# A change to a kernel

A Trainium2 kernel in Tile. Each change is traced through the code before it is run; then its result is given, and at the end why.

## The inputs

From the reference program:

~~~python
D_MODEL = 1024
BATCH = 1
SEQ = 1024
DEPTH = 1
CHUNK = 64
Q_BLOCK = 128
EPS = 1e-6
DA_HEADS = 4
DA_HEAD_DIM = 64
DA_V_DIM = 2 * DA_HEAD_DIM
DA_WIDTH = DA_HEADS * DA_V_DIM
ALIBI_MAX = 8.0
RET_HEADS = 4
RET_QK_DIM = 64
RET_V_DIM = 128
RET_WIDTH = RET_HEADS * RET_V_DIM
MIX_WIDTH = DA_WIDTH + RET_WIDTH
DA_Q_COLS = DA_HEADS * 2 * DA_HEAD_DIM
DA_K_COLS = DA_HEADS * 2 * DA_HEAD_DIM
DA_V_COLS = DA_WIDTH
RET_Q_COLS = RET_HEADS * RET_QK_DIM
RET_K_COLS = RET_HEADS * RET_QK_DIM
RET_V_COLS = RET_WIDTH
RET_G_COLS = RET_WIDTH
IN_COLS = DA_Q_COLS + DA_K_COLS + DA_V_COLS + RET_Q_COLS + RET_K_COLS + RET_V_COLS + RET_G_COLS
MOE_GROUPS = 4
MOE_EXPERTS_PER_GROUP = 8
MOE_EXPERTS = MOE_GROUPS * MOE_EXPERTS_PER_GROUP
MOE_TOP_K = 2
MOE_HIDDEN = 512
MOE_BLOCK = 128
N_MIXERS = 4
D_FF = 4 * D_MODEL
RMS_EPS = 1e-6
CONV_KERNEL = 31
SHORT_CONV = 3
FOX_HEADS = 16
FOX_HEAD_DIM = D_MODEL // FOX_HEADS
GLA_HEADS = 4
GLA_DK = D_MODEL // 2
GLA_DV = D_MODEL
def setup_inputs(seed=0):
    out = dict(first_inputs(seed))
    for name, value in second_inputs(seed + 1).items():
        if name != "x":
            out[name + "_2"] = value
    return out
def setup_inputs(seed=0):
    import zlib
    import numpy as np
    out = dict(_drawn_inputs(seed))
    spreads = {}
    factors = {'da_lambda_q2': 8.0,
     'router_group_b': 4.538,
     'router_expert_b': 3.091,
     'a_b_in_2': 4.532,
     'a_ln_b_2': 5.151,
     'a_b_out_2': 3.086}
    for name, (base, spread) in spreads.items():
        noise = np.random.default_rng([zlib.crc32(name.encode()), seed]).standard_normal(out[name].shape)
        drawn = base * np.exp(spread * noise) if base else spread * noise
        out[name] = __import__('jax').numpy.asarray(drawn.astype(out[name].dtype))
    for name, factor in factors.items():
        out[name] = (out[name] * factor).astype(out[name].dtype)
    return out
~~~

## The kernel

This version passes the check below. Parts that the changes do not touch are left out, as marked.

~~~python
import math
from contextlib import ExitStack
import concourse.bass as bass
import concourse.tile as tile
from concourse import mybir
F32 = mybir.dt.float32
F32R = mybir.dt.float32r
BF16 = mybir.dt.bfloat16
I32 = mybir.dt.int32
AF = mybir.ActivationFunctionType
ALU = mybir.AluOpType
AX = mybir.AxisListType
PSUM = bass.MemoryType.PSUM
DRAM = bass.MemoryType.DRAM
S = 1024
D = 1024
# ... lines 17 to 29 left out
def split(nc, hi, lo, src):
    return nc.scalar.activation(hi, src, AF.Copy), nc.vector.tensor_tensor(lo, src, f32(hi), op=ALU.subtract)
def host_consts():
    import numpy as np
    p = np.arange(128)[:, None]
    ident = np.eye(128)
    k = np.arange(1024)[None, :] - 896
    dist = -np.abs(p - k).astype(np.float64)
    dist[(k // 64) > (p // 64)] = -1.0e30
    lg = np.log1p(-np.exp2(-5.0 - np.arange(4)))
    out = [ident, dist]
    cc = np.arange(RC)[None, :]
    for pr in range(2):
        for h in (2 * pr, 2 * pr + 1):
            for j in range(2):
                rel = cc - 128 * j - p
                out.append(np.where(rel >= 0, np.exp(lg[h] * np.maximum(rel, 0)), 0.0))
    for pr in range(2):
        hh = 2 * pr + (np.arange(128) // 64)
        for h in (2 * pr, 2 * pr + 1):
            out.append(np.exp(lg[h] * (cc + 1.0)))
        for j in range(2):
            out.append(np.exp(lg[hh][None, :] * (RC - 1.0 - 128 * j - p)))
    return np.ascontiguousarray(np.concatenate([np.broadcast_to(o, (128, o.shape[1])) for o in out], 1), dtype=np.float32)
T4 = 17
WP = 4
CM = 1.6
N0 = 15
NEED0 = 22.5
SH5 = 8
def rstd_col(nc, c, out, m, t):
    V = nc.vector
    V.tensor_scalar(t.bitcast(I32), m.bitcast(I32), 1, None, op0=ALU.logical_shift_right)
    V.tensor_scalar(out.bitcast(I32), t.bitcast(I32), -1, 0x5F3759DF, op0=ALU.mult, op1=ALU.add)
    for _ in range(3):
        V.tensor_tensor(t, out, out, op=ALU.mult)
        V.scalar_tensor_tensor(t, t, -0.5, m, op0=ALU.mult, op1=ALU.mult)
        V.scalar_tensor_tensor(out, t, 1.5, out, op0=ALU.add, op1=ALU.mult)
def pipe(gens, late=0):
    live, todo = [], list(gens)
    while live or todo:
        if todo:
            live.insert(late * len(live), todo.pop(0))
        for t in list(live):
            if next(t, 0) == 0:
                live.remove(t)
        yield
def order(tc, ins, after, sync=False):
    kind = mybir.DependencyClass.Sync if sync else mybir.DependencyClass.NoSync
    tc.add_manual_dep(ins.ins, after.ins.name, mybir.DependencyInfo(kind, mybir.DependencyReason.DATA), reason="order")
def pooler(tc, ctx):
    return lambda n, b, **k: ctx.enter_context(tc.tile_pool(name=n, bufs=b, reuse_waits="tile", **k))
def columns(c, tc, dst, rows, ps, tag):
    nc = tc.nc
    n = rows.shape[0]
    pt = ps.tile([128, 512], F32, tag=tag, name="pcol")
    nc.tensor.transpose(pt[:, 0:n], rows, c.ident[:n, :n])
    nc.vector.tensor_copy(dst, pt[:, 0:n])
def phase1a(c, tc, a, mixT):
    nc = tc.nc
    A, V = nc.scalar, nc.vector
    with ExitStack() as ctx:
        pool = pooler(tc, ctx)
        cst = pool("p1c", 1)
        whl = pool("whl", 2)
        ap = pool("ap", 2)
        cst2 = pool("p1d", 1)
        stg = pool("stg", 4)
        t4 = pool("t4", T4)
        sp = pool("sp", 2)
# ... lines 100 to 107 stand in the diff
        def big(name, dt=F32R):
            return t4.tile([128, S], dt, tag="t4", name=name)
        gcol = cst.tile([128, KT], F32, name="gcol")
        grow = cst.tile([KT, 128], F32, name="grow")
        nc.sync.dma_start(out=grow, in_=a["attn_norm_g"].rearrange("o (k p) -> (o k) p", p=128))
        xhl = [c.xw.tile([128, 2, S], F32R, tag="xw", name="xhl") for _ in range(KT)]
        loaded = []
        def load_x():
            for i in range(len(loaded), len(loaded) + 4):
                x = big("x", F32)
                nc.sync.dma_start(out=x, in_=a["x"][0, i * 128:(i + 1) * 128, :])
                loaded.append(x)
        load_x()
        units = []
        for h in range(4):
            units += [h, 4 + h, 8 + h]
        for p in range(2):
            units += [12 + p, 14 + p, 16 + 2 * p, 17 + 2 * p, 20 + 2 * p, 21 + 2 * p]
        W = {}
        def load_w(n):
            if n >= len(units) or n in W:
                return
            ct = units[n]
            st = stg.tile([128, KT, 128], F32, name="wst")
            nc.sync.dma_start(out=st, in_=a["w_in"][0][:, ct * 128:(ct + 1) * 128].rearrange("(k p) c -> p k c", p=128))
            wh = whl.tile([128, KT, 128], F32R, name="wh")
            wl = whl.tile([128, KT, 128], F32R, name="wl")
            split(nc, wh, wl, st)
            W[n] = wh, wl
        load_w(0)
        load_x()
        load_w(1)
        columns(c, tc, gcol, grow, ps, "mm")
        def normed(half):
            xs = loaded[4 * half:4 * half + 4]
            for x in xs:
                sq = sp.tile([128, D], F32, tag="cs1", name="sq")
                ms = sm.tile([128, 1], F32, name="ms")
                rs = sm.tile([128, 2], F32, name="rs")
                A.activation(sq, x, AF.Square, accum_out=ms)
                V.tensor_scalar(ms, ms, 1.0 / D, EPS, op0=ALU.mult, op1=ALU.add)
                rstd_col(nc, c, rs[:, 0:1], ms, rs[:, 1:2])
                V.tensor_scalar(x, x, rs[:, 0:1], None, op0=ALU.mult)
            for k in range(KT):
                pt = ps.tile([128, 512], F32, tag="mm", name="pt")
                for j in range(4):
                    nc.tensor.transpose(pt[:, j * 128:(j + 1) * 128], xs[j][:, k * 128:(k + 1) * 128], c.ident)
                o = slice(half * 512, half * 512 + 512)
                A.activation(xhl[k][:, 0, o], pt, AF.Copy, scale=gcol[:, k:k + 1])
                V.scalar_tensor_tensor(xhl[k][:, 1, o], pt, gcol[:, k:k + 1], f32(xhl[k][:, 0, o]),
                                       op0=ALU.mult, op1=ALU.subtract)
        normed(0)
        sg = cst.tile([128, 1], F32, name="sg")
        nc.sync.dma_start(out=sg, in_=a["da_subln_g"].rearrange("o p -> p o"))
        lams = sp.tile([128, 4, 64], F32, tag="cs0", bufs=4, name="lams")
        for i, n in enumerate(("q1", "k1", "q2", "k2")):
            ap_ = a["da_lambda_" + n]
            nc.sync.dma_start(out=lams[:, i], in_=bass.AP(tensor=ap_.tensor, offset=ap_.offset,
                                                          ap=[[0, 128], [1, 64]]))
        bias = cst.tile([128, 1024], F32, name="dist")
        nc.sync.dma_start(out=bias, in_=a["consts"][:, 128:1152])
        V.tensor_scalar(sg, sg, -0.8 * math.sqrt(2.0), None, op0=ALU.mult)
        lam = cst.tile([128, 4], F32, name="lam")
        for i in range(2):
            V.tensor_tensor_reduce(out=lams[:, 2 * i], in0=lams[:, 2 * i], in1=lams[:, 2 * i + 1], scale=1.0,
                                   scalar=0.0, op0=ALU.mult, op1=ALU.add, accum_out=lam[:, i:i + 1])
        A.activation(lam[:, 0:2], lam[:, 0:2], AF.Exp)
        V.tensor_tensor(lam[:, 2:3], lam[:, 0:1], lam[:, 1:2], op=ALU.subtract)
        V.tensor_scalar(lam[:, 3:4], lam[:, 2:3], 0.8 - 0.6 * math.exp(0.0), None, op0=ALU.add)
        lam = lam[:, 3:4]
        outs = []
        def load_out(n):
            while len(outs) < n:
                k = len(outs)
                st = stg.tile([128, KT, 128], F32, name="wst")
                nc.sync.dma_start(out=st.rearrange("p k c -> p (k c)"), in_=a["w_out"][0][k * 128:k * 128 + 128, :])
                outs.append(st)
        soon = []
        def flush():
            while soon:
                soon.pop(0)()
        def proj(first, evacs):
            load_w(first)
            halves_ = [(u, half) for u in range(len(evacs)) for half in range(2)]
            if first == 0:
                halves_[1:3] = halves_[2:0:-1]
            if first == 22:
                halves_.sort(key=lambda x: x[1])
                load_w(23)
                load_out(WP)
            for at, (u, half) in enumerate(halves_):
                n = first + u
                load_w(n + 1)
                if first == 0 and (u, half) == (0, 1):
                    normed(1)
                wh, wl = W[n]
                p = ps.tile([128, 512], F32, tag="mm", name="pp")
                o = slice(half * 512, half * 512 + 512)
                for k in range(KT):
                    mm3(nc, p, wh[:, k], wl[:, k], xhl[k][:, 0, o], xhl[k][:, 1, o], k == 0, k == KT - 1)
                    if k == 1:
                        flush()
                    if k % 2 == 1 and k < KT - 1:
                        yield first + 0.5 * at - 0.25
                evacs[u](p, half)
                yield first + 0.5 * at
        def head_norms(parts, gain, tables=None):
            pm = ps_s.tile([128, 2, 512], F32, tag="S", name="pm")
# ... lines 216 to 222 stand in the diff
            if tables:
                order(tc, ln, tables)
            A.activation(r, r, AF.Exp, scale=-0.5)
            V.tensor_tensor(t, r, r, op=ALU.mult)
            V.scalar_tensor_tensor(t, pm, EPS, t, op0=ALU.add, op1=ALU.mult)
            V.scalar_tensor_tensor(t, t, -1.5, r, op0=ALU.add, op1=ALU.mult)
            for z, (o, row, half) in enumerate(parts):
                gain(o, t[:, z], z)
                nc.gpsimd.dma_start(out=mixT[half][row * 128:(row + 1) * 128, :], in_=o)
        HALF = [slice(0, 512), slice(512, 1024)]
        def natural(vt, half, dst):
            pt = ps.tile([128, 4, 128], F32, tag="mm", name="pv")
            for j in range(4):
                nc.tensor.transpose(pt[:, j], vt[:, half * 512 + j * 128:half * 512 + (j + 1) * 128], c.ident)
            split(nc, dst[0], dst[1], pt)
        class DA:
            def __init__(s, h):
                s.h = h
            def evacs(s):
                s.Q0, s.Q1, s.K0, s.K1, s.L0, s.L1 = (big(n) for n in ("Q0", "Q1", "K0", "K1", "L0", "L1"))
                s.vh = t4.tile([128, 8, 128], F32R, tag="t4", name="vh")
                s.vl = t4.tile([128, 8, 128], F32R, tag="t4", name="vl")
                s.vt = big("vT", F32)
                sc = 0.125 / SLOPES[s.h]
                def evq(p, half):
                    o = slice(half * 512, half * 512 + 512)
                    A.activation(s.Q0[0:64, o], p[0:64], AF.Copy, scale=sc)
                    A.activation(s.Q1[64:128, o], p[64:128], AF.Copy, scale=sc)
                    V.scalar_tensor_tensor(s.Q0[64:128, o], p[0:64], sc, f32(s.Q0[0:64, o]),
                                           op0=ALU.mult, op1=ALU.subtract)
                    V.scalar_tensor_tensor(s.Q1[0:64, o], p[64:128], sc, f32(s.Q1[64:128, o]),
                                           op0=ALU.mult, op1=ALU.subtract)
                def evk(p, half):
                    o = slice(half * 512, half * 512 + 512)
                    A.activation(s.K0[0:64, o], p[0:64], AF.Copy)
                    A.activation(s.K1[64:128, o], p[64:128], AF.Copy)
                    for r in (slice(0, 64), slice(64, 128)):
                        V.tensor_tensor(s.L0[r, o], p[0:64], f32(s.K0[0:64, o]), op=ALU.subtract)
                        V.tensor_tensor(s.L1[r, o], p[64:128], f32(s.K1[64:128, o]), op=ALU.subtract)
                    A.activation(s.K0[64:128, o], p[0:64], AF.Copy)
                    A.activation(s.K1[0:64, o], p[64:128], AF.Copy)
                def evv(p, half):
                    o = slice(half * 512, half * 512 + 512)
                    A.activation(s.vt[:, o], p, AF.Copy)
                    soon.append(lambda: natural(s.vt, half, [t[:, 4 * half:4 * half + 4] for t in (s.vh, s.vl)]))
                return [evq, evk, evv]
            def scores(s, i):
                h = s.h
                K = (i + 1) * 128
                qs = slice(i * 128, (i + 1) * 128)
                l = sm.tile([128, 4], F32, name="l")
                pr = []
                for m in range(2):
                    p = ps_s.tile([128, 1024], F32, tag="S", name="S")
                    Q, Kt, Lt = (s.Q0, s.K0, s.L0) if m == 0 else (s.Q1, s.K1, s.L1)
                    for k0 in range(0, K, 512):
                        n = min(512, max(256, K - k0))
                        nc.tensor.matmul(p[:, k0:k0 + n], lhsT=Q[:, qs], rhs=Kt[:, k0:k0 + n], start=True, stop=False)
                        nc.tensor.matmul(p[:, k0:k0 + n], lhsT=Q[:, qs], rhs=Lt[:, k0:k0 + n], start=False, stop=True)
                    e = sp.tile([128, 1024], F32, tag=f"cs{m}", name=f"s{m}", bufs=4 - 2 * m)
                    nm = sm.tile([128, 1], F32, name=f"nm{m}")
                    V.tensor_tensor_reduce(out=e[:, :K], in0=p[:, :K], in1=bias[:, 1024 - K:], scale=-SLOPES[h],
                                           scalar=3.0e38, op0=ALU.add, op1=ALU.min, accum_out=nm)
                    A.activation(e[:, :K], e[:, :K], AF.Exp, scale=-1.0, bias=nm, accum_out=l[:, m:m + 1])
# ... lines 287 to 298 left out
            def turn(s, b, kk):
                pt = ps.tile([128, 2, 256], F32, tag="mm", name="pa")
                for j in range(2):
                    kt = 2 * kk + j
                    for z in range(2):
                        nc.tensor.transpose(pt[:, j, z * 128:(z + 1) * 128], s.at[2 * b + z][:, kt * 128:(kt + 1) * 128], c.ident)
                ah = ap.tile([128, 2, 256], F32R, name="ah")
                al = ap.tile([128, 2, 256], F32R, name="al")
                split(nc, ah, al, pt)
                s.aT[b, kk] = ah, al
            def av(s, b, kk):
                if kk == 0:
                    s.po = ps.tile([128, 256], F32, tag="mm", name="po")
# ... lines 312 to 315 left out
                if kk == b:
                    A.activation(s.o[:, b * 256:(b + 1) * 256], s.po, AF.Copy)
            def steps(s):
# ... lines 319 to 324 left out
                for i in range(8):
# ... lines 326 to 328 left out
                    for _ in range(3):
# ... lines 330 to 335 left out
                def gain(o_, t, z):
                    V.scalar_tensor_tensor(o_, o_, sg, t, op0=ALU.mult, op1=ALU.mult)
                out.append((1.0, lambda: head_norms([(s.o[:, t], s.h, half) for half, t in enumerate(HALF)], gain)))
# ... lines 339 to 347 left out
        class RET:
            def __init__(s, pr):
                s.pr = pr
            def evacs(s):
# ... lines 352 to 363 left out
                def evq(p, half):
                    o = slice(half * 512, half * 512 + 512)
                    split(nc, s.qh[:, o], s.ql[:, o], p)
                def evk(p, half):
                    o = slice(half * 512, half * 512 + 512)
                    A.activation(s.kh[:, o], p, AF.Copy, scale=0.125)
                    V.scalar_tensor_tensor(s.kl[:, o], p, 0.125, f32(s.kh[:, o]), op0=ALU.mult, op1=ALU.subtract)
                    A.activation(s.kd[:, o], p, AF.Copy, scale=0.125)
                    def turn():
                        pt = ps.tile([128, 4, 128], F32, tag="mm", name="pk")
                        for j in range(4):
                            nc.tensor.transpose(pt[:, j], s.kd[:, half * 512 + j * 128:half * 512 + (j + 1) * 128], c.ident)
                        kn = sp.tile([128, 4, 128], F32, tag="cs1", name="kn")
                        V.tensor_tensor(kn.rearrange("p (n j) d -> p n j d", j=2), pt.rearrange("p (n j) d -> p n j d", j=2),
                                        kdec[:, None].to_broadcast([128, 2, 2, 128]), op=ALU.mult)
                        split(nc, s.kdh[:, 4 * half:4 * half + 4], s.kdl[:, 4 * half:4 * half + 4], kn)
                    soon.append(turn)
                def evv(z):
                    vt = big("vT", F32)
                    def ev(p, half):
                        o = slice(half * 512, half * 512 + 512)
                        A.activation(vt[:, o], p, AF.Copy)
# ... lines 386 to 395 left out
            def intra(s, n, z):
                cs = slice(n * RC, (n + 1) * RC)
                r = slice(64 * z, 64 * z + 64)
                p = ps.tile([128, 2, RC], F32, tag="mm", name="pS")
                for j in range(2):
                    kk = slice(n * RC + j * 128, n * RC + j * 128 + 128)
                    mm3(nc, p[:, j], s.kh[r, kk], s.kl[r, kk], s.qh[r, cs], s.ql[r, cs], True, True)
                t = sp.tile([128, 2, RC], F32, tag="cs0", bufs=4, name="rt")
# ... lines 404 to 406 left out
                split(nc, ah, al, t)
                s.a[z] = ah, al
            def outer(s, n, z):
                cs = slice(n * RC, (n + 1) * RC)
                r = slice(64 * z, 64 * z + 64)
                ah, al = s.a[z]
                po = ps.tile([128, 2, 256], F32, tag="mm", name="po")
# ... lines 414 to 422 left out
                else:
                    A.activation(s.o[z][:, cs], po[:, 0], AF.Copy)
            def state(s, n):
                pk = ps.tile([128, 2, 128], F32, tag="mm", name="pkv")
# ... lines 427 to 431 left out
                new = sm.tile([128, 128], F32, name="state", bufs=2)
                for z in range(2):
                    r = slice(64 * z, 64 * z + 64)
# ... lines 435 to 439 left out
                sh = sm.tile([128, 128], F32R, name="sth", bufs=2)
                sl = sm.tile([128, 128], F32R, name="stl", bufs=2)
                split(nc, sh, sl, new)
                s.new = [new, sh, sl]
            def steps(s):
# ... lines 445 to 451 left out
                for n in range(4):
# ... lines 453 to 456 left out
                    if n < 3:
                        out.append((0.7, lambda n=n: s.state(n)))
                        out.append((0.0, shift))
                return out
            def norms(s, half):
# ... lines 462 to 465 left out
                def gain(o_, t, z):
                    V.scalar_tensor_tensor(o_, o_, -math.sqrt(2.0), t, op0=ALU.mult, op1=ALU.mult)
                    V.tensor_tensor(o_, o_, s.g[z][:, ts], op=ALU.mult)
                head_norms([(s.o[z][:, ts], 4 + 2 * s.pr + z, half) for z in range(2)], gain, s.tables)
# ... lines 470 to 476 left out
        def all_proj():
            for n, e in zip(first, evacs):
# ... lines 479 to 494 left out
        for g, who in enumerate(da + ret):
# ... lines 496 to 500 left out
            total = sum(x for x, _ in st)
# ... lines 502 to 504 left out
            for f_n, (cost, f) in enumerate(st):
# ... lines 506 to 530 left out
        for k in range(KT):
            load_out(k + 1)
            c.wo.append(c.xw.tile([128, 2, D], F32R, tag="xw", name="wo"))
            c.out_splits.append(split(nc, c.wo[k][:, 0], c.wo[k][:, 1], outs[k].rearrange("p k c -> p (k c)")))
        ret[1].norms(1)
def setup(c, tc, const, a):
    nc = tc.nc
    c.ident = const.tile([128, 128], F32, name="ident")
    nc.sync.dma_start(out=c.ident, in_=a["consts"][:, 0:128])
# ... lines 540 to 553 left out
class Routing:
    def __init__(s, c, tc, pool, ps):
        s.c, s.tc, s.ps = c, tc, ps
        nc = tc.nc
        V = nc.vector
        rp = pool("rt", 1)
        s.rg = pool("rtg", 1)
        s.pt = pool("psrt", 1, space=PSUM).tile([CAP, 2, 32], F32, name="pt")
        T = lambda name, *sh, dt=F32: rp.tile([128, *sh], dt, name=name)
# ... lines 563 to 572 left out
        s.slot = T("slot", CAP)
        nc.gpsimd.iota(s.slot, pattern=[[1, CAP]], base=0, channel_multiplier=0, allow_small_or_imprecise_dtypes=True)
# ... lines 575 to 579 left out
    def group(s, g, L):
        c, nc = s.c, s.tc.nc
        V = nc.vector
        T = lambda name, *sh, dt=F32: s.rg.tile([128, *sh], dt, name=name)
# ... lines 584 to 592 left out
        V.tensor_reduce(out=gm, in_=G, axis=AX.X, op=ALU.max)
# ... lines 594 to 596 left out
        V.tensor_tensor(ge, G, gm[..., None].to_broadcast([128, 2, 4]), op=ALU.subtract)
        nc.scalar.activation(ge, ge, AF.Exp)
        pe = T("pe", 2, 4, 8)
        V.tensor_tensor(pe, E, ohg[..., None].to_broadcast([128, 2, 4, 8]), op=ALU.mult)
        e8 = T("e8", 2, 8)
        V.tensor_reduce(out=e8, in_=pe.rearrange("p t g e -> p t e g"), axis=AX.X, op=ALU.add)
        m = T("m12", 2, 2)
        oh = T("oh12", 2, 2, 8)
        V.tensor_reduce(out=m[:, 0], in_=e8, axis=AX.X, op=ALU.max)
        first_max(oh[:, 0], e8, 8, m[:, 0])
        V.scalar_tensor_tensor(e8, oh[:, 0], -BIG, e8, op0=ALU.mult, op1=ALU.add)
        V.tensor_reduce(out=m[:, 1], in_=e8, axis=AX.X, op=ALU.max)
# ... lines 609 to 616 left out
        cum = s.rg.tile([128, 3, 32], BF16, name="cum", bufs=2)
# ... lines 618 to 621 left out
        pr = s.ps.tile([128, 2, 32], F32, tag="mm", name="pr")
# ... lines 623 to 626 left out
            s.pc = s.ps.tile([128, 32], F32, tag="mm", name="pc")
            nc.tensor.matmul(s.pc, lhsT=s.oneb, rhs=s.cum, start=True, stop=True)
        yield
        gp = T("gp", 2)
        V.tensor_reduce(out=gp, in_=ge, axis=AX.X, op=ALU.add)
# ... lines 632 to 634 left out
        V.scalar_tensor_tensor(gp, x, 1.0, gp, op0=ALU.add, op1=ALU.mult)
        w = T("w", 2, 2)
        V.reciprocal(w[:, 0], gp)
        V.tensor_tensor(w[:, 1], w[:, 0], x, op=ALU.mult)
        P = T("P", 2, 2, 2, 32)
        for j in range(2):
            for z, v in enumerate((s.tok1[:, 2 * g:2 * g + 2], w[:, j])):
                V.tensor_tensor(P[:, j, z], M3[:, j], v[..., None].to_broadcast([128, 2, 32]), op=ALU.mult)
        rk = T("rk", 2, 2)
        pm = T("pm", 2, 2, 32)
        for j in range(2):
            V.tensor_tensor(pm[:, j], M3[:, j], pr, op=ALU.mult)
        V.tensor_reduce(out=rk, in_=pm, axis=AX.X, op=ALU.add)
# ... lines 648 to 659 left out
        for j in range(2):
            V.tensor_tensor(pm[:, j], M3[:, j], wo[:, j][..., None].to_broadcast([128, 2, 32]), op=ALU.mult)
        V.tensor_tensor(c.wov[:, 2 * g:2 * g + 2], pm[:, 0], pm[:, 1], op=ALU.add)
# ... lines 663 to 665 left out
        V = s.tc.nc.vector
# ... lines 667 to 676 left out
        V.tensor_reduce(out=c.count[:, 32:33], in_=s.pc, axis=AX.X, op=ALU.max)
def phase1b(c, tc, a, mixT, h1, xn2):
    nc = tc.nc
    A, V = nc.scalar, nc.vector
    with ExitStack() as ctx:
# ... lines 682 to 686 left out
        sm = pool("smb", 4)
# ... lines 688 to 692 left out
        def load(i):
            ts = slice(i * 128, i * 128 + 128)
            m = mxp.tile([128, KT, 128], F32, name="m")
            o = slice(i % 4 * 128, i % 4 * 128 + 128)
# ... lines 697 to 712 left out
        def tile_(i):
            ts = slice(i * 128, i * 128 + 128)
# ... lines 715 to 717 left out
            first = split(nc, mh, ml, m)
# ... lines 719 to 724 left out
            if i % 2 == 0:
                group[i // 2] = sm.tile([128, 2, 36], F32, name="L", bufs=2)
# ... lines 727 to 729 left out
            def out(n, k):
                if k == 0:
                    pw.append(psw.tile([128, 512], F32, tag="mm", name="pw"))
                ns = slice(n * 512, n * 512 + 512)
# ... lines 734 to 740 left out
            for q in range(2):
                pt = ps.tile([128, 4, 128], F32, tag="mm", name="px")
                for j in range(4):
                    nc.tensor.transpose(pt[:, j], x[:, (4 * q + j) * 128:(4 * q + j + 1) * 128], c.ident)
                A.activation(xt[:, 4 * q:4 * q + 4], pt, AF.Copy)
            nc.gpsimd.dma_start(out=h1[ts, :], in_=x)
            xn = xp.tile([128, KT, 128], F32, name="xn", bufs=1)
            ms = sm.tile([128, 1], F32, name="ms")
            rs = sm.tile([128, 2], F32, name="rs")
            A.activation(xn.rearrange("t j p -> t (j p)"), x, AF.Square, accum_out=ms)
            V.tensor_scalar(ms, ms, 1.0 / D, EPS, op0=ALU.mult, op1=ALU.add)
            rstd_col(nc, c, rs[:, 0:1], ms, rs[:, 1:2])
            V.scalar_tensor_tensor(xn.rearrange("t j p -> t p j"), x.rearrange("t (p j) -> t p j", j=KT),
                                   rs[:, 0:1], gb.rearrange("t (p j) -> t p j", j=KT),
                                   op0=ALU.mult, op1=ALU.mult)
            c.stored = nc.gpsimd.dma_start(out=xn2[ts, :], in_=xn.rearrange("t j p -> t (j p)"))
            pl = ps.tile([128, 36], F32, tag="mm", name="pl")
            for k in range(KT):
                nc.tensor.matmul(pl, lhsT=xt[:, k], rhs=wr[:, k], start=k == 0, stop=k == KT - 1)
            V.scalar_tensor_tensor(L[:, i % 2], pl, rs[:, 0:1], rb, op0=ALU.mult, op1=ALU.add)
# ... lines 761 to 764 left out
        for _ in pipe([tile_(i) for i in range(8)], LATE):
# ... lines 766 to 774 left out
    t = (c.hold if z in HOLD else c.raw if z < R1 else c.raw2).tile([128, 2048], F32, tag="raw", name="raw")
# ... lines 776 to 786 left out
class Parts:
    def __init__(s, c, tc, a, pool):
        s.c, s.tc, s.a, s.pool = c, tc, a, pool
        s.place = {m: 4 * n for n, m in enumerate(USE)}
# ... lines 791 to 802 left out
    def upto(s, n):
        nc, raws = s.tc.nc, s.c.raws
        while len(s.parts) < n:
# ... lines 806 to 811 left out
            s.acts.append(nc.scalar.activation(th, src, AF.Copy))
# ... lines 813 to 818 left out
def phase2(c, tc, parts, xn2, h1):
    nc = tc.nc
    with ExitStack() as ctx:
# ... lines 822 to 828 left out
        turned = {}
        def turn(e):
            xh = xtp.tile([128, KT, CAP], F32R, name="xth")
            xl = xtp.tile([128, KT, CAP], F32R, name="xtl")
            for q in range(2):
                pt = pst.tile([128, 4, CAP], F32, tag="t", name="pt")
                for j in range(4):
                    last = nc.tensor.transpose(pt[:, j], c.xg[e % XG][:CAP, (4 * q + j) * 128:(4 * q + j + 1) * 128], c.ident[:CAP, :CAP])
                split(nc, xh[:, 4 * q:4 * q + 4], xl[:, 4 * q:4 * q + 4], pt)
            turned[e] = xh, xl
            return last
        pg = {}
        def project(e, i, z):
            if z == 0:
                pg[e, i] = psg.tile([CAP, 512], F32, tag="g", name="pg")
            xh, xl = turned[e]
            for j in range(4):
# ... lines 846 to 848 left out
                f = slice(j % 2 * 512, j % 2 * 512 + 512)
# ... lines 850 to 853 left out
        def last(y, py):
            c.h0 = c.hold.tile([128, 2, D], F32, tag="raw", name="h0")
# ... lines 856 to 862 left out
            half = [slice(n * 512, n * 512 + 512) for n in range(2)]
            c.last = [nc.scalar.activation(y[:, o], py[n], AF.Copy, scale=c.sw[:, 31:32]) for n, o in enumerate(half)]
# ... lines 865 to 872 left out
        for e in range(32):
# ... lines 874 to 888 left out
            for j in range(4):
                nc.tensor.transpose(pt[:, j], h[:, j], c.ident[:CAP, :CAP])
            hh = hp.tile([128, 4, CAP], F32R, name="hh")
            hl = hp.tile([128, 4, CAP], F32R, name="hl_")
            parts.after(lambda: nc.scalar.activation(hh, pt, AF.Copy), (e, 2), HQ)
            nc.vector.tensor_tensor(hl, pt, f32(hh), op=ALU.subtract)
            gate(e + 1, 1)
            py = [psy.tile([CAP, 512], F32, tag="y", name="py") for _ in range(2)]
            for z in range(2):
                ws = [parts.quarter((e, 2), 2 * z + k) for k in range(2)]
                for n, k in sorted([(n, k) for n in range(2) for k in range(2)], key=lambda v: v[e < 31]):
                    f = slice(n * 512, n * 512 + 512)
# ... lines 901 to 905 left out
            else:
                for n in range(2):
                    o = slice(n * 512, n * 512 + 512)
                    parts.after(lambda: nc.scalar.activation(y[:, o], py[n], AF.Copy, scale=c.sw[:, e:e + 1]), (e + 1, 1), YQ + n)
# ... lines 910 to 912 left out
def overflow(c, tc, a, xn2, h1):
# ... lines 914 to 916 left out
    with tc.If(most > CAP):
        with ExitStack() as ctx:
# ... lines 919 to 922 left out
            with tc.For_i(0, 32) as e:
                n_e = nc.values_load(c.count[0:1, bass.ds(e, 1)], min_val=0, max_val=S)
                with tc.If(n_e > CAP):
                    col = op.tile([128, NT], F32, name="ocol")
                    nc.vector.tensor_copy(col, c.wov[:, :, bass.ds(e, 1)].rearrange("p t o -> p (t o)"))
                    for z in range(4):
                        f = slice(z * 128, z * 128 + 128)
# ... lines 930 to 935 left out
                        for t in range(NT):
                            ts = slice(t * 128, (t + 1) * 128)
# ... lines 938 to 940 left out
                            for q in range(2):
                                pt = ps.tile([128, 4, 128], F32, tag="opt", name="opt")
                                for j in range(4):
                                    nc.tensor.transpose(pt[:, j], x[:, 4 * q + j], c.ident)
                                nc.vector.tensor_copy(xT[:, 4 * q:4 * q + 4], pt)
                            pg = []
                            for i in range(2):
                                pg.append(ps.tile([128, 128], F32, name=f"opg{i}", bufs=1))
# ... lines 949 to 956 left out
                            nc.tensor.transpose(pt, h, c.ident)
                            nc.vector.tensor_copy(hT, pt)
                            py = []
                            for n in range(2):
                                py.append(ps.tile([128, 512], F32, name=f"opy{n}", bufs=1))
# ... lines 962 to 964 left out
                            for n in range(2):
                                ns = slice(n * 512, n * 512 + 512)
# ... lines 967 to 969 left out
NB = 512
# ... lines 971 to 984 left out
        s.tc, s.eng, s.cost, s.t, s.after = tc, eng, cost, 0.0, None
# ... lines 986 to 997 left out
        s.after = s.last
# ... lines 999 to 1016 left out
def phase3(c, tc, a, h1, x2d, out):
    nc = Counted(tc)
    A, V = nc.scalar, nc.vector
    with ExitStack() as ctx:
# ... lines 1021 to 1027 left out
        gp = [pool("g30", 8), pool("g31", 8)]
        tp = [pool("t30", 2), pool("t31", 2)]
        sm = pool("sm3", 4)
        psw = pool("ps3w", 4, space=PSUM)
        psm = pool("ps3m", 2, space=PSUM)
        psl = pool("ps3l", 2, space=PSUM)
        def bank(p, name, shape=(128, 512)):
            return p.tile(list(shape), F32, tag="mm", name=name)
        def pair(name, dt=F32):
            pairs[0] += 1
            held = pairs[0] % 9 in (8, 0)
            return (c.hold if held else w8).tile([128, 2, 1024], dt, tag="raw" if held else "w8", name=name)
# ... lines 1040 to 1045 left out
        bin_, cb, lng, lnb, mixg, mlpg = (c.cols[:, i:j] for i, j in ((248, 264), (264, 272), (272, 280), (280, 288), (288, 296), (296, 304)))
# ... lines 1047 to 1073 left out
        I_MLP.append([mlp_items(q) for q in range(NQ)])
# ... lines 1075 to 1078 left out
                raw = rawp.tile([128, 1024], F32, name="raw")
                nc.sync.dma_start(out=raw.rearrange("p (k c) -> p k c", k=src.shape[1]), in_=src)
                raws.append(raw)
        def weights(n, extra=1):
            while len(ws) < min(n + 1 + extra, len(items)):
# ... lines 1084 to 1086 left out
                hl = pair("whl", F32R)
                if w in POOL_W:
                    A.activation(hl[:, 0], raws[w], AF.Copy)
                    nc.gpsimd.tensor_tensor(hl[:, 1], raws[w], f32(hl[:, 0]), op=ALU.subtract)
                else:
                    s = split(nc, hl[:, 0], hl[:, 1], raws[w])
# ... lines 1093 to 1096 left out
                ws.append([hl[:, i].rearrange("p (k c) -> p k c", k=k) for i in range(2)])
                ahead(w + 3)
            return ws[n]
        taps, fresh, aside = [[], []], [], []
        nc.aside = 0.0
        summed = [0]
        def conv_steps(b, ct, g):
            end = g[:, 30:30 + NB]
            if b == 0 and ct in POOL_CT:
                t = tp[b].tile([128, NB], F32, name=f"cv{b}")
                A.activation(t, g[:, 0:NB], AF.Identity, scale=cw[:, 0, ct:ct + 1], bias=cb[:, ct:ct + 1])
                yield
                for k in range(1, 31):
                    u = tp[1].tile([128, NB], F32, tag="cv1", name="u")
                    before = A.last
                    order(tc, A.activation(u, g[:, k:k + NB], AF.Copy, scale=cw[:, k, ct:ct + 1]), before)
                    yield nc.gpsimd.tensor_tensor(t if k < 30 else end, u, t, op=ALU.add)
                return
            m = PE_TAPS if b == 0 else 0
            if b == 0:
                t = bank(psl if summed[0] // 2 % 2 else psm, "pc")
                summed[0] += 1
            else:
                t = tp[b].tile([128, NB], F32, name=f"cv{b}")
            for k in range(m):
                dg = sm.tile([128, 128], F32, tag="dg", name="dg")
                A.activation(dg, c.ident, AF.Copy, scale=cw[:, k, ct:ct + 1])
                nc.tensor.matmul(t, lhsT=dg, rhs=g[:, k:k + NB], start=k == 0, stop=k == m - 1)
            yield
            if m:
                A.activation(t, t, AF.Identity, bias=cb[:, ct:ct + 1])
            else:
                A.activation(t, g[:, 0:NB], AF.Identity, scale=cw[:, 0, ct:ct + 1], bias=cb[:, ct:ct + 1])
            for k in range(max(m, 1), 31):
                yield V.scalar_tensor_tensor(t if k < 30 else end, g[:, k:k + NB], cw[:, k, ct:ct + 1], t,
                                             op0=ALU.mult, op1=ALU.add)
        def pump(lead=0.0, blocks=(0, 1)):
            while nc.aside < nc.tensor.t + 1.0 and aside:
                if aside[0] in fresh:
                    break
                nc.aside += POOL_TAP
                if next(aside[0], None) is None:
                    aside.pop(0)
            for b in blocks:
                while nc.lag() > -lead and taps[b]:
                    for chain in taps[b][:2]:
                        if chain in fresh:
                            fresh.remove(chain)
                            next(chain)
                        if next(chain, None) is None:
                            taps[b].remove(chain)
        fg = row("final_norm_g", nc.sync)
        ld = {}
        def load(n):
            if n < 4:
                ld[n] = pair("h")
                for z in range(2):
                    i = 2 * n + z
                    nc.gpsimd.dma_start(out=ld[n][:, z], in_=h1[i * 128:i * 128 + 128, :])
        weights(0, EX)
        ld[0] = c.h0
        load(1)
        X = [[xp.tile([128, 8, NB], F32R, name=f"x{z}{b}") for z in ("h", "l")] for b in range(2)]
# ... lines 1160 to 1172 stand in the diff
        def where(i):
            b = i // 4
            return b, slice((i - 4 * b) * 128, (i - 4 * b) * 128 + 128)
        def first_norms(n):
            ms = sm.tile([128, 2, 2], F32, name="ms2")
            rs = sm.tile([128, 2, 2, 2], F32, name="rs2")
            h, s = ld.pop(n), pair("s")
            for z in range(2):
                A.activation(junk, h[:, z], AF.Square, accum_out=ms[:, 0, z:z + 1])
                V.tensor_tensor(s[:, z], h[:, z], fg, op=ALU.mult)
                A.activation(junk, s[:, z], AF.Square, accum_out=ms[:, 1, z:z + 1])
            yield
            V.tensor_scalar(ms[:, 0], ms[:, 0], 1.0 / D, EPS, op0=ALU.mult, op1=ALU.add)
# ... lines 1186 to 1192 stand in the diff
            b, o = n // 2, slice((n % 2) * 256, (n % 2) * 256 + 256)
# ... lines 1194 to 1200 stand in the diff
                nc.gpsimd.dma_start(out=x2d[i * 128:i * 128 + 128, :], in_=s[:, z])
            yield
        def a_in(ct, b, lo=0, hi=NB):
            n = hi - lo
            w = [weights(2 * ct + z) for z in range(2)]
            if g[b][ct] is None:
                g[b][ct] = gp[b].tile([128, NB + 30], F32, tag="g", name="g")
                if b == 0:
                    V.memset(g[b][ct][:, 0:30], 0.0)
                else:
                    A.activation(g[1][ct][:, 0:30], halo[:, ct], AF.Copy)
            t = g[b][ct]
            pp = []
            for wh, wl in w:
                p = bank(psw, "pin")
                for k in range(8):
                    mm3(nc, p[:, :n], wh[:, k], wl[:, k], X[b][0][:, k, lo:hi], X[b][1][:, k, lo:hi], k == 0, k == 7)
                pp.append(p)
                while fresh:
                    next(fresh.pop())
                yield
            sg = sm.tile([128, 512], F32, tag="w", bufs=3, name="sig")
            A.activation(sg[:, :n], pp[0][:, :n], AF.Sigmoid, bias=bin_[:, 8 + ct:9 + ct])
            V.scalar_tensor_tensor(t[:, 30 + lo:30 + hi], pp[1][:, :n], bin_[:, ct:ct + 1], sg[:, :n],
                                   op0=ALU.add, op1=ALU.mult)
            if hi == NB:
                if b == 0:
                    A.activation(halo[:, ct], t[:, NB:NB + 30], AF.Copy)
                side = b == 0 and ct in POOL_CT
                chain = conv_steps(b, ct, t)
                (aside if side else taps[b]).append(chain)
                fresh.append(chain)
                if side:
                    nc.aside = max(nc.aside, nc.tensor.t + 2.0)
            yield
        def ln(b):
            st = sm.tile([128, 4, 2, 6], F32, name="bst", bufs=1)
            mv = sm.tile([128, 4, 2], F32, name="mv", bufs=1)
            rs = sm.tile([128, 3, 4, 1], F32, name="rsl", bufs=1)
            ts = [t[:, z] for t in (pair("cvT"), pair("cvT")) for z in range(2)]
            banks = [psl, psm] if b == 0 else [psl]
            for q in range(2):
                for i in range(4):
                    pt = bank(banks[i % len(banks)], "pl", (128, 4, 128))
                    for j in range(4):
                        nc.tensor.transpose(pt[:, j], g[b][4 * q + j][:, 30 + i * 128:158 + i * 128], c.ident)
                    pf = pt.rearrange("p j t -> p (j t)")
                    A.activation(ts[i][:, q * 512:q * 512 + 512], pf, AF.Copy)
                    V.bn_stats(st[:, i, q], pf)
                    yield
            for i in range(4):
                V.bn_aggr(mv[:, i], st[:, i])
            var = mv[:, :, 1:2]
            V.tensor_scalar(var, var, EPS, None, op0=ALU.add)
            rstd_col(nc, c, rs[:, 0], var, rs[:, 1])
            for i in range(4):
                V.tensor_scalar(ts[i], ts[i], mv[:, i, 0:1], rs[:, 0, i], op0=ALU.subtract, op1=ALU.mult)
            if b == 0:
                V.hold()
            yield
            for k in range(8):
                pt = bank(banks[k % len(banks)], "pl", (128, 4, 128))
                for i in range(4):
                    nc.tensor.transpose(pt[:, i], ts[i][:, k * 128:(k + 1) * 128], c.ident)
                s = sm.tile([128, NB], F32, tag="w", bufs=3, name="ss")
                A.activation(s, pt.rearrange("p i t -> p (i t)"), AF.Silu, scale=lng[:, k:k + 1], bias=lnb[:, k:k + 1])
                if b == 0:
                    if k in HK:
                        V.tensor_copy(X[b][0][:, k], s)
                    else:
                        A.activation(X[b][0][:, k], s, AF.Copy)
                    yield V.tensor_tensor(X[b][1][:, k], s, f32(X[b][0][:, k]), op=ALU.subtract)
                else:
                    yield split(nc, X[b][0][:, k], X[b][1][:, k], s)
            if b == 0:
                V.hold()
        acc = {}
        def a_out(b):
            bo = row("a_b_out_2")
            mine = range(4 * b, 4 * b + 4)
            for i in mine:
                if i % 2 == 0:
                    t = pair("acc")
                acc[i] = t[:, i % 2]
                nc.gpsimd.dma_start(out=acc[i], in_=x2d[i * 128:i * 128 + 128, :])
            ms = sm.tile([128, 4], F32, name="ms")
            rs = sm.tile([128, 2, 4], F32, name="rs")
            for q in range(4):
                d = slice(q * 256, q * 256 + 256)
                w = [weights(I_OUT[b] + 2 * q + z) for z in range(2)]
                ps_ = []
                def part(i, k):
                    _, o = where(i)
                    wh, wl = w[k // 4]
                    mm3(nc, ps_[i - 4 * b], X[b][0][:, k, o], X[b][1][:, k, o], wh[:, k % 4], wl[:, k % 4], k == 0, k == 7)
                if q == 0 and KO:
                    ps_ += [bank(p, "po")[:, :256] for p in (psw, psw, psm, psm)]
                    for k in range(8):
                        for i in mine:
                            part(i, k)
                for i in mine:
                    if not (q == 0 and KO):
                        ps_.append(bank(psw, "po")[:, :256])
                        for k in range(8):
                            part(i, k)
                    if q == 0:
                        V.tensor_tensor(acc[i], acc[i], bo, op=ALU.add)
                    V.tensor_tensor(acc[i][:, d], acc[i][:, d], ps_[i - 4 * b], op=ALU.add)
                    if q == 3:
                        A.activation(junk, acc[i], AF.Square, accum_out=ms[:, i - 4 * b:i - 4 * b + 1])
# ... lines 1311 to 1321 stand in the diff
            w = NB if odd else NB + 30
            return [p.tile([128, w], F32R, tag=f"cv{b}" if odd else "g", name="hid") for _ in range(2)]
        count = [0, 0]
        def mlp(b, q):
            n = I_MLP[b][q]
            hid = []
            for f in range(4):
                hh, hl = hidden(b, count[b] % 5 == 4)
                count[b] += 1
                hid.append((hh, hl))
                wh, wl = weights(n + f)
                p = bank(psm, "pf")
                for k in range(8):
                    mm3(nc, p, wh[:, k], wl[:, k], X[b][0][:, k], X[b][1][:, k], k == 0, k == 7)
                r = sm.tile([128, 512], F32, tag="w", bufs=3, name="relu")
                A.activation(r, p, AF.Relu)
                A.activation(r, r, AF.Square)
                split(nc, hh[:, :NB], hl[:, :NB], r)
                yield
            n += 4
            for z in range(2):
                d = slice(z * 512, z * 512 + 512)
                w = [weights(n + 2 * z + j) for j in range(2)]
                for i in range(4 * b, 4 * b + 4):
                    _, o = where(i)
                    py = bank(psw, "py")
                    for f in range(4):
                        wh, wl = w[f // 2]
                        mm3(nc, py, hid[f][0][:, o], hid[f][1][:, o], wh[:, f % 2], wl[:, f % 2], f == 0, f == 3)
                    V.tensor_tensor(acc[i][:, d], acc[i][:, d], py, op=ALU.add)
                    if q == LAST:
                        nc.gpsimd.dma_start(out=out[0, i * 128:i * 128 + 128, d], in_=acc[i][:, d])
                    yield
        def run(gen, *how):
            for _ in gen:
                if how:
                    pump(*how)
        norm = [first_norms(n) for n in range(4)]
        for n in ORD:
            next(norm[n])
        run(a_in(0, 0, 0, 256))
        load(2)
        next(norm[1])
        load(3)
        run(a_in(0, 0, 256, 512))
        nc.level()
        next(norm[2])
        run(a_in(1, 0), LEAD, (0,))
        next(norm[2])
        next(norm[3])
        next(norm[2])
        run(a_in(2, 0), LEAD, (0,))
        next(norm[3])
        next(norm[3])
        for ct in range(3, 8):
            run(a_in(ct - 3, 1), LEAD, (0,))
            run(a_in(ct, 0), LEAD, (0,))
        run(a_in(5, 1), LEAD, (0,))
        def rest():
            for ct in (6, 7):
                yield from a_in(ct, 1)
        fill = rest()
        while len(taps[0]) > 2:
            pump(V.t - nc.tensor.t + 0.1, (0,))
        for chain in aside:
            for _ in chain:
# ... lines 1388 to 1390 left out
        for _ in range(4):
# ... lines 1392 to 1395 left out
        for n, _ in enumerate(steps):
# ... lines 1397 to 1400 left out
        for q in a_out(0):
            if q < 3:
                pump()
            if q == 4:
                for _ in fill:
# ... lines 1406 to 1408 left out
        for q in range(LAST):
            for _ in mlp(0, q):
# ... lines 1411 to 1416 left out
        for _ in steps or ln(1):
            pass
        for q in a_out(1):
            if q == 4:
                last = mlp(0, LAST)
                for _ in range(4):
                    next(last)
        for _ in last:
            pass
        for q in range(NQ):
            for _ in mlp(1, q):
                pass
def model(tc, a, out):
    c = Ctx()
    with ExitStack() as ctx:
        dram = ctx.enter_context(tc.tile_pool(name="dram", bufs=1, space=DRAM))
        c.const = ctx.enter_context(tc.tile_pool(name="const", bufs=1))
# ... lines 1434 to 1489 left out
~~~

## The check

Each version is built for the chip and then run in the instruction-level simulator with its race detector on. The run must end, and the outputs must be finite and agree with the reference within bounds. A version can fail by a data race, a semaphore race, a deadlock, NaN or inf, wrong values, a read of memory that it has not written, or a refusal by the build. The simulator fills memory that was never written with NaN and refuses most reads of bytes that still belong to an earlier tile. Tile gives a tile its slot at its first write; tiles of one tag take their slots in the order in which the code first writes them, while other ready work may be reordered; a deadlock over slots is found when the kernel is built.

## Change 1, to the kernel above

~~~diff
--- before.py
+++ after.py
@@ -100,8 +100,10 @@
         sm = pool("sm", 4)
         ps_s = pool("ps_s", 2, space=PSUM)
         ps = pool("ps", 4, space=PSUM)
-        c.ones_mean = cst2.tile([128, 128], F32, name="ones_mean")
-        V.memset(c.ones_mean, 1.0 / 128)
+        ones = sm.tile([128, 128], F32, tag="state", bufs=2, name="ones")
+        V.memset(ones, 1.0 / 128)
+        c.ones_mean = cst2.tile([128, 128], F32R, name="ones_mean")
+        V.tensor_copy(c.ones_mean, ones)
         c.eps2 = cst2.tile([128, 1], F32, name="eps2")
         V.memset(c.eps2, 2.0 * EPS)
         A.preload_act_table_set("natural_log_exp_and_others")
@@ -216,7 +218,10 @@
             for z, (o, _, _) in enumerate(parts):
                 sq = sp.tile([128, 512], F32, tag="cs0", bufs=4, name="osq")
                 A.activation(sq, o, AF.Square)
-                nc.tensor.matmul(pm[:, z], lhsT=c.ones_mean, rhs=sq, start=True, stop=True)
+                sp_ = sp.tile([128, 2, 512], F32R, tag="cs0", bufs=4, name="osp")
+                split(nc, sp_[:, 0], sp_[:, 1], sq)
+                for y in range(2):
+                    nc.tensor.matmul(pm[:, z], lhsT=c.ones_mean, rhs=sp_[:, y], start=y == 0, stop=y == 1)
             r = sp.tile([128, 2, 512], F32, tag="cs1", name="ors")
             t = sp.tile([128, 2, 512], F32, tag="cs0", bufs=4, name="ort")
             ln = A.activation(r, pm, AF.Ln, scale=2.0, bias=c.eps2)
@@ -1160,13 +1165,15 @@
         g = [[None] * 8, [None] * 8]
         halo = cst.tile([128, 8, 30], F32, name="halo")
         junk = cst.tile([128, D], BF16, name="junk")
-        def diagonal(r):
-            dg = sm.tile([128, 128], F32, tag="dg", name="dg")
-            V.tensor_scalar(dg, c.ident, r, None, op0=ALU.mult)
-            return dg
-        def turned(b, o, k, ys, dgs, gain, pt):
-            for j, (y, dg) in enumerate(zip(ys, dgs)):
-                nc.tensor.matmul(pt[:, j * 128:j * 128 + 128], lhsT=y[:, k * 128:(k + 1) * 128], rhs=dg, start=True, stop=True)
+        def scaled(y, x, r, z):
+            if z % 2:
+                A.activation(y, x, AF.Copy, scale=r)
+            else:
+                V.tensor_scalar(y, x, r, None, op0=ALU.mult)
+            return y
+        def turned(b, o, k, ys, gain, pt):
+            for j, y in enumerate(ys):
+                nc.tensor.transpose(pt[:, j * 128:j * 128 + 128], y[:, k * 128:(k + 1) * 128], c.ident)
             A.activation(X[b][0][:, k, o], pt, AF.Copy, scale=gain[:, k:k + 1])
             return V.scalar_tensor_tensor(X[b][1][:, k, o], pt, gain[:, k:k + 1], f32(X[b][0][:, k, o]),
                                           op0=ALU.mult, op1=ALU.subtract)
@@ -1186,7 +1193,7 @@
             V.tensor_scalar(ms[:, 1], ms[:, 1], 1.0 / D, None, op0=ALU.mult)
             V.scalar_tensor_tensor(ms[:, 1], ms[:, 0], EPS, ms[:, 1], op0=ALU.mult, op1=ALU.add)
             rstd_col(nc, c, rs[:, 0], ms, rs[:, 1])
-            dgs = [diagonal(rs[:, 0, 1, z:z + 1]) for z in range(2)]
+            ys = [scaled(h[:, z], s[:, z], rs[:, 0, 1, z:z + 1], z) for z in range(2)]
             if n == 0:
                 V.hold()
             yield
@@ -1194,7 +1201,7 @@
             for k in range(8):
                 if k % 2 == 0:
                     pt = bank(psl, "pt")
-                turned(b, o, k, [s[:, 0], s[:, 1]], dgs, mixg, pt[:, (k % 2) * 256:(k % 2) * 256 + 256])
+                turned(b, o, k, ys, mixg, pt[:, (k % 2) * 256:(k % 2) * 256 + 256])
             for z in range(2):
                 i = 2 * n + z
                 A.activation(s[:, z], s[:, z], AF.Copy, scale=rs[:, 0, 0, z:z + 1])
@@ -1311,11 +1318,13 @@
                     yield q
             V.tensor_scalar(ms, ms, 1.0 / D, EPS, op0=ALU.mult, op1=ALU.add)
             rstd_col(nc, c, rs[:, 0], ms, rs[:, 1])
-            dgs = [diagonal(rs[:, 0, j:j + 1]) for j in range(4)]
+            ys = [t[:, z] for t in (pair("y"), pair("y")) for z in range(2)]
+            for j, i in enumerate(mine):
+                scaled(ys[j], acc[i], rs[:, 0, j:j + 1], j)
             V.hold()
             yield 4
             for k in range(8):
-                turned(b, slice(0, NB), k, [acc[i] for i in mine], dgs, mlpg, bank(psl, "pt"))
+                turned(b, slice(0, NB), k, ys, mlpg, bank(psl, "pt"))
             yield 5
         def hidden(b, odd):
             p = tp[b] if odd else gp[b]
~~~

### Trace

1. The hunks, in order.
 - Phase1a constants: `ones` in `sm`, tag "state", [128,128] F32; `c.ones_mean` becomes F32R.
 - `head_norms`: `sp_`, [128,2,512] F32R, tag "cs0"; two matmuls per `pm[:, z]`.
 - Phase 3 helpers: `diagonal` goes, `scaled` comes; `turned` uses transposes.
 - `first_norms`: `ys` is written into `h`.
 - Its `turned` call reads `ys` instead of `s`.
 - `a_out`: two new `pair("y")` tiles per call, read by `turned`.

2. Constants. `V.memset(ones, 1.0 / 128)` precedes `V.tensor_copy(c.ones_mean, ones)`. 1/128 is a power of two, so F32R keeps it exactly. `ones` is dead after the copy, so its slot is free for `state`. The size is 512 bytes per partition, as for `state`. This closes.

3. `head_norms` slots. Is there a cycle in "cs0" with four slots? The order is sq0, sp0, sq1, sp1, t. `sq` is released by `split`, and `sp_` by two matmuls. Two free slots suffice. In DA the call is appended after all the query steps, so the `s.at` tiles have been read by then in code order. In RET, `rt` is released by `split(nc, ah, al, t)`. `sp_` is 4 KiB, the size of the score tile of that tag. The printed lines show no cycle.

4. Its arithmetic. `pm[:, 0]` and `pm[:, 1]` are 512 fp32 each, one bank each. `start=y == 0, stop=y == 1` opens and closes one group before the next begins in another bank, so neither clears the other's bits, as the Trainium skill's PSUM page describes. Both operands are F32R, and hi plus lo restores the square. This closes.

5. `first_norms`. Does writing `h[:, z]` destroy a needed value? `h` was read by `Square` and by the multiply into `s`, both earlier; Tile orders the write after those reads. For n of 1 to 3 `ld.pop(n)` removes the only printed handle; for n = 0 `c.h0` remains, and no printed line reads it again. `s` is still unscaled when `scaled` reads it, and is scaled by `rs[:, 0, 0, z]` only after `turned`. The result is (s·r) transposed, the same as s times a diagonal matrix. ScalarE with a [128,1] scale and VectorE with a [128,1] scalar both work in SBUF. `h` now lives until the third stage of its norm; that stage needs X and `psl` banks but no later pair, so its release does not depend on a later weight. This closes.

6. Pairs in `a_out`. The rule is `held = pairs[0] % 9 in (8, 0)`: such a pair goes to `c.hold`, tag "raw"; the other seven of nine go to `w8`. Two new pairs per `a_out` shift every later number by two. The buffer counts are in left-out lines; the 7:2 rotation suggests seven in `w8` and two in `c.hold`. The counter is taken to start at 0.

7. Count up to `a_out(0)`. The tiles h1, h2, h3 and s0..s3 make 7. `weights(15)` with extra 1 makes `w0..w16`, 17 more, total 24. `ln(0)` takes cvT as 25 and 26. acc of block 0 is 27 and 28: 27 % 9 = 0, so the pair of rows 0 and 1 sits in hold. The weights 17..24 of `a_out(0)` are 29..36. 35 and 36 are held, and with one hold slot occupied they can pass through the other one after another.

8. First new pairs. y is 37 and 38, residues 1 and 2, both in `w8`. They are read by `turned`, then free. Two accs, one prefetched weight, the two weights that the rest of `fill` reads and two ys do not fill nine slots. This call closes.

9. Up to `a_out(1)`. `mlp` takes 4 + 4 weights, and D_FF = 4096 over 512 per q gives eight q, LAST = 7. Seven of them consume items 24..79, with `w80` prefetched, so `w25..w80` are 56 pairs; `ln(1)` adds 2. That brings the total to 38 + 58 = 96. acc of block 1 becomes 97 and 98, where before the change it was 95 and 96 (residues 5 and 6, both in `w8`). Now 98 % 9 = 8, so the pair of rows 6 and 7 goes to hold.

10. Who holds the hold slots now? acc 27 is released only by `mlp(0, LAST)`, through `nc.gpsimd.dma_start(out=out[...], in_=acc[i][:, d])`. acc 98 is released only at the end of `mlp(1, LAST)`. The next pair, 99, residue 0, is `w81`, needed by `part(i, k)` for k of 4..7 in q = 0. With two slots it must wait for acc 27. Could `mlp(0, LAST)` run first? It comes from `a_out(1)` yielding 4, so its tiles are written later in code, and its "pf" banks are in `psm`. If KO is set, both `psm` banks belong to q = 0 of `a_out(1)`, which waits for `w81`. That is a cycle. Without KO this point is not settled here.

11. A second place, independent of acc 27. `w82..w88` are 100..106, so the y pairs of `a_out(1)` are 107 and 108, residues 8 and 0: both held, and both needed together, since each `turned` transposes from all four `ys` into one bank. With acc 98 in one of two slots, only one slot can ever serve them. The second y waits for the first; the first is released after the transposes of k = 7; those need the second. acc 98 needs `mlp(1, q)`, which reads the X[1] that `turned` writes. No reordering breaks this ring.

12. Sensitivity. If left-out lines put one more pair before acc of block 1, its numbers become residues 8 and 0 and both land in hold, which is worse. Two more would put the ys at residues 1 and 2 with one acc in hold, and the run would go on. A hold pool of four or more slots would also clear it. The counter's start and `c.hold`'s size are not printed.

13. Weighing. Steps 2 to 5 leave values, operands and ordering sound. The serious find is the shift of the nine-slot rotation: two y pairs alive together in hold beside the long-lived acc of block 1, with `w81` blocked perhaps earlier. It should show as a slot deadlock when the kernel is built, subject to the unseen pool sizes.

Verdict before the run: it deadlocks (chance of passing: 33 in 100).

### Result

The version deadlocked.

~~~text
DeadlockException: Deadlock detected!
Tile raw_17962 (needed by I-17963, InstDMACopy from kernel.py::1085) is waiting for a slot of tag 'raw' (without tag= or offset=, a tile's tag is its name) of pool 'raw3' (bufs=3); all of that tag's slots are held by raw_17787, raw_17792, raw_17925.
Tile y_17915 (needed by I-17918, InstTensorScalarPtr from kernel.py::995) is waiting for a slot of tag 'raw' of pool 'hold' (bufs=2); all of that tag's slots are held by acc_17433, y_17914.
Tile pf_18038 (needed by I-18039, InstMatmult from kernel.py::995) is waiting for a slot of tag 'mm' of pool 'ps3m' (bufs=2); all of that tag's slots are held by pf_17964, pf_18001.
Tile pt_18082 (needed by I-18083, InstMatmult from kernel.py::995) is waiting for a slot of tag 'mm' of pool 'ps3l' (bufs=2); all of that tag's slots are held by pt_18068, pt_18075.
If the tiles on a line above must be live at the same time, raise bufs= for their tag or give some of them another tag.
  line 1495, in kernel: with tile.TileContext(nc) as tc:
~~~

## Trying a fix

Step 11: the y pairs of `a_out(1)` have residues 8 and 0. `y_17915` waits for `hold` (bufs=2), held by `acc_17433` and `y_17914`. The repair tried here keeps ys out of `hold` and out of the counter, whose shift put an acc there.

~~~diff
--- before.py
+++ after.py
@@ -1319,5 +1319,6 @@
             V.tensor_scalar(ms, ms, 1.0 / D, EPS, op0=ALU.mult, op1=ALU.add)
             rstd_col(nc, c, rs[:, 0], ms, rs[:, 1])
-            ys = [t[:, z] for t in (pair("y"), pair("y")) for z in range(2)]
+            yw = [w8.tile([128, 2, 1024], F32, tag="w8", name="y") for _ in range(2)]
+            ys = [t[:, z] for t in yw for z in range(2)]
             for j, i in enumerate(mine):
                 scaled(ys[j], acc[i], rs[:, 0, j:j + 1], j)
~~~

Uncounted ys move the accs of block 1 back to residues 5 and 6, and no y asks for `hold`. Those of block 0 stay in `w8`. The risk is `w8`, likely seven slots: in `a_out(1)` up to four accs, one prefetched weight and two ys make seven. A further weight can follow once `mlp(0, LAST)` has read the prefetched one, so this should pass. No tag grows in bytes. Chance of passing: 80 in 100.

The patched version passed the check.

The run confirms that two `y` tiles taken from `w8` outside the counter clear the deadlock; it was not run on a chip. It does not show the size of `w8`, or that four accs lie there: the forecast's "likely seven" and its tally guess at left-out lines. The patch cures the fault for the check and adds no explicit order. It gives up only the ys' share of `hold`; the scaled copies and transposes stay.

## Why change 1 failed

The rule is the code's own: in `pair`, `held = pairs[0] % 9 in (8, 0)` picks the pool by a running number, blind to how long a tile lives. Each `turned` transposes from all four `ys`, so both pairs must be live together. The acc in the other slot is released only by the store in `mlp(1, LAST)`, which reads the X[1] that `turned` writes, so the second y pair can never get a slot. Before the change `a_out` made no y pair: `diagonal` used small `dg` tiles from `sm`, outside the counter, and no later number moved.

On a chip. The build stops while the instructions are being ordered, so no program exists and nothing reaches a chip.

The trace in hindsight. The forecast of a deadlock was right. Step 11 decided it, and the message settles that hold has two slots. Step 6 inferred that size and took the counter to start at 0, because the lines that set them are left out.

Step 10's "acc 98 is released only at the end of" is right, but its ring over `w81` did not arise, because the build got as far as the y pairs with no acc of block 0 in hold. It left the point open without KO. The message does not name the pairs by number, so 107 and 108 fit it without being proved.

Step 7 is false where it puts the acc pair of rows 0 and 1 in hold, and step 10 where it makes `w81` wait for that pair. The `pf` tiles numbered between the y and `pt` tiles belong to `mlp(0, LAST)`, and one of them still waits, so no acc of block 0 has been released. Yet the two hold slots belong to a y pair and to an acc that by its number is of block 1. The count up to `a_out(0)` must therefore differ from the trace's, through lines that are left out. Steps 8 and 9 count on from it; the message does not show the residues 1 and 2 of step 8. The message bears out where step 9 puts the accs of block 1, residues 7 and 8, but its distance of 70 pairs from the first acc of block 0 to the first of block 1 would put the former at residue 0 again, in hold, so that distance is false too. The patched version restores the old pair numbers, since its y tiles bypass `pair`.

To carry over. When a change adds allocations to a helper that picks its pool by a running counter, recount which later tiles land in the small pool and whether two that must be live together meet a long-lived one there.
